# A change to a kernel

A Trainium2 kernel in Tile. Each change is traced through the code before it is run; then its result is given, and at the end why.

## The inputs

From the reference program:

~~~python
D_MODEL = 1024
BATCH = 1
SEQ = 256
DEPTH = 2
GRID_W = 64
CTX_LEN = 256
WIN_H = 8
WIN_W = 16
HD_A = 64
H_A = D_MODEL // 2 // HD_A
H_B = 4
DV_B = D_MODEL // 2 // H_B
DK_B = DV_B // 2
MLSTM_CHUNK = 64
HD_C = 128
H_C = D_MODEL // HD_C
KV_C = max(H_C // 4, 1)
Q_BLOCK = 128
ROPE_THETA = 10000.0
N_EXPERTS = 16
N_GROUPS = 4
EXP_PER_GROUP = N_EXPERTS // N_GROUPS
TOP_K = 2
D_FF_EXPERT = D_MODEL // 2
N_EVEN = (DEPTH + 1) // 2
N_ODD = DEPTH // 2
D_MIX = H_A * HD_A + H_B * DV_B
SIZES_EVEN = (H_A * HD_A, H_A * HD_A, H_A * HD_A,
              H_B * DK_B, H_B * DK_B, H_B * DV_B, H_B * DV_B, 4 * H_B)
D_IN_EVEN = sum(SIZES_EVEN)
SIZES_ODD = (H_C * HD_C, KV_C * HD_C, KV_C * HD_C)
D_IN_ODD = sum(SIZES_ODD)
EPS = 1e-6
NEG_BIG = -1e30
kernel_name = "hybrid_natten_mlstm_gqa_moe_prefix"
_drawn_inputs = setup_inputs
def setup_inputs(seed: int = 0) -> dict:
    key = jax.random.key(seed)
    ks = jax.random.split(key, 32)
    D = D_MODEL
    def nrm(k, shape, scale):
        return jax.random.normal(k, shape, jnp.float32) * scale
    i_b = nrm(ks[13], (N_EVEN, 2, H_B), 0.1)
    f_b = 3.0 + 3.0 * jax.random.uniform(ks[14], (N_EVEN, 2, H_B), jnp.float32)
    mlstm_gate_b = jnp.stack([i_b[:, 0], f_b[:, 0], i_b[:, 1], f_b[:, 1]], axis=1).reshape(N_EVEN, 4 * H_B)
    return {
        "x": nrm(ks[0], (BATCH, SEQ, D), 1.0),
        "c": nrm(ks[1], (BATCH, D), 1.0),
        "ctx": nrm(ks[2], (BATCH, CTX_LEN, D), 1.0),
        "c_ctx": nrm(ks[3], (D,), 1.0),
        "ada_w": nrm(ks[4], (DEPTH, D, 6 * D), 0.5 * D ** -0.5),
        "ada_b": nrm(ks[5], (DEPTH, 6 * D), 0.02),
        "norm_mix_g": 1.0 + nrm(ks[6], (DEPTH, D), 0.05),
        "norm_ffn_g": 1.0 + nrm(ks[7], (DEPTH, D), 0.05),
        "even_w_in": nrm(ks[8], (N_EVEN, D, D_IN_EVEN), D ** -0.5),
        "even_w_out": nrm(ks[9], (N_EVEN, D_MIX, D), D_MIX ** -0.5),
        "na_q_norm_g": 1.0 + nrm(ks[10], (N_EVEN, HD_A), 0.05),
        "na_k_norm_g": 1.0 + nrm(ks[11], (N_EVEN, HD_A), 0.05),
        "na_rpb": nrm(ks[12], (N_EVEN, H_A, 2 * WIN_H - 1, 2 * WIN_W - 1), 0.02),
        "mlstm_gate_b": mlstm_gate_b,
        "mlstm_norm_g": 1.0 + nrm(ks[15], (N_EVEN, H_B * DV_B), 0.05),
        "odd_w_in": nrm(ks[16], (N_ODD, D, D_IN_ODD), D ** -0.5),
        "odd_w_out": nrm(ks[17], (N_ODD, H_C * HD_C, D), (H_C * HD_C) ** -0.5),
        "gqa_q_norm_g": 1.0 + nrm(ks[18], (N_ODD, HD_C), 0.05),
        "gqa_k_norm_g": 1.0 + nrm(ks[19], (N_ODD, HD_C), 0.05),
        "router_w": nrm(ks[20], (D, N_EXPERTS), D ** -0.5),
        "router_b": nrm(ks[21], (N_EXPERTS,), 0.01),
        "exp_w1": nrm(ks[22], (DEPTH, N_EXPERTS, D, D_FF_EXPERT), D ** -0.5),
        "exp_w3": nrm(ks[23], (DEPTH, N_EXPERTS, D, D_FF_EXPERT), D ** -0.5),
        "exp_w2": nrm(ks[24], (DEPTH, N_EXPERTS, D_FF_EXPERT, D), D_FF_EXPERT ** -0.5),
    }
def setup_inputs(seed=0):
    import zlib
    import numpy as np
    out = dict(_drawn_inputs(seed))
    spreads = {}
    factors = {'na_q_norm_g': 8.0,
     'na_k_norm_g': 8.0,
     'na_rpb': 31.159,
     'mlstm_norm_g': 3.077,
     'gqa_q_norm_g': 8.0,
     'gqa_k_norm_g': 8.0}
    for name, (base, spread) in spreads.items():
        noise = np.random.default_rng([zlib.crc32(name.encode()), seed]).standard_normal(out[name].shape)
        drawn = base * np.exp(spread * noise) if base else spread * noise
        out[name] = __import__('jax').numpy.asarray(drawn.astype(out[name].dtype))
    for name, factor in factors.items():
        out[name] = (out[name] * factor).astype(out[name].dtype)
    return out
~~~

## The kernel

This version passes the check below. Parts that the changes do not touch are left out, as marked.

~~~python
import math
from contextlib import ExitStack
import concourse.bass as bass
import concourse.tile as tile
from concourse import mybir
F32 = mybir.dt.float32
F32R = mybir.dt.float32r
I32 = mybir.dt.int32
AF = mybir.ActivationFunctionType
OP = mybir.AluOpType
AX = mybir.AxisListType
PSUM = bass.MemoryType.PSUM
DRAM = bass.MemoryType.DRAM
P = 128
D = 1024
J = D // P
L = 256
S = 256
T = L + S
NB = T // P
H_A, HD_A = 8, 64
H_B, DK_B, DV_B = 4, 64, 128
H_C, HD_C, KV_C = 8, 128, 2
NE = 16
F = 512
EPS = 1e-6
NEG = -1e30
CAP, HALF = 128, 64
FAR = -3000.0
SMALL = (("c", (J, 2)), ("ada_b", (2, 6, J)), ("norm_mix", (2, J)), ("norm_ffn", (2, J)), ("na_q", (1,)), ("na_k", (1,)),
         ("mng", (H_B,)), ("gate_b", (1,)), ("rw", (J, 32)), ("rb", (NE,)), ("gqa", (2,)))
SMALLS = sum(math.prod(d) for _, d in SMALL)
CLR = 2
TA = 4
EARLY = [6,0,0,0,5,0,0,0]
BGA = [2]*4
BGM = [[0,1,0,1]]*4
RING3 = 4
DIRECT = 2
LOOPAT=1
LOOK1=4
A1T='a'
A1A=[2,2,2,2,1,0]
A1B=[0]*4
A1C=[2,1]*4
BGP=0
BGQ=0
# ... lines 48 to 54 stand in the diff
PBUF=3
YSB=2
ACB=1
AH1=0
# ... lines 59 to 65 stand in the diff
YT=11
# ... lines 67 to 73 stand in the diff
    with ctx:
        _model(tc, nc, ctx, A, out, dbg or {})
def _model(tc, nc, ctx, A, out, dbg):
    V, SC, PE, GP, SY = nc.vector, nc.scalar, nc.tensor, nc.gpsimd, nc.sync
    const = ctx.enter_context(tc.tile_pool(name="const", bufs=1, reuse_waits="tile"))
    ring = ctx.enter_context(tc.tile_pool(name="ring", bufs=RING1, reuse_waits="tile"))
    psum = ctx.enter_context(tc.tile_pool(name="psum", bufs=1, space=PSUM))
    dram = ctx.enter_context(tc.tile_pool(name="dram", bufs=1, space=DRAM))
    PB = {"a": 2, "t": 2, "o": 2, "pj": 1, "ad": 1}
    def pt_(shape, tag, dt=F32):
        return psum.tile(shape, dt, tag=tag, name=tag, bufs=PB[tag])
    def wt_(shape, tag, dt=F32):
        pool = cur["late"] if tag in cur.get("lt", ()) else cur["wk"]
        return pool.tile(shape, dt, tag=tag, name=tag, bufs=cur["wb"].get(tag, 1))
    cur = {}
    def dump(name, ap):
        if name in dbg:
            SY.dma_start(dbg[name], ap)
    rings = [ring] * RING1
    pinned = []
    def pin(d):
        if pinned and pinned[0] is nc.cur_bb:
            tc.add_manual_dep(d.ins, pinned[1], mybir.DependencyInfo(mybir.DependencyClass.NoSync, mybir.DependencyReason.DATA), reason="order")
        pinned[:] = [nc.cur_bb, d.ins.name]
    def slot_pool():
        rings.append(rings.pop(0))
        return rings[-1]
    def wslot():
        pool = slot_pool()
        return pool.tile([P, 2048], F32, tag="w", name="w")
    def wtile(src, a, c, pool=None, t=None):
        if t is None:
            t = (pool or slot_pool()).tile([P, 2048], F32, tag="w", name="w")
        t = t.rearrange("p (a c) -> p a c", a=a)
        pin(SY.dma_start(t, src))
        return t
    xst = ExitStack()
    xp = xst.enter_context(tc.tile_pool(name="xp", bufs=1, side="right", reuse_waits="tile"))
    XT = xp.tile([P, J, T], F32, name="XT")
    smt = const.tile([P, SMALLS], F32, name="smt")
    SY.dma_start(smt, A["smalls"])
    xsrc = A["xT"].rearrange("(j p) t -> p j t", p=P)
    SY.dma_start(XT, xsrc)
    small, at_ = {}, 0
    for name, dims in SMALL:
        n = math.prod(dims)
        t = smt[:, at_:at_ + n]
        if len(dims) > 1:
            ax = "abc"[:len(dims)]
            t = t.rearrange(f"p ({' '.join(ax)}) -> p {' '.join(ax)}", **dict(zip(ax, dims)))
        small[name] = t
        at_ += n
    jp = const.tile([P, P], F32, name="jp")
    GP.iota(jp, pattern=[[1, P]], base=0, channel_multiplier=-1, allow_small_or_imprecise_dtypes=True)
    slots = const.tile([P, P], F32, name="slots")
    GP.iota(slots, pattern=[[1, P]], base=0, channel_multiplier=0, allow_small_or_imprecise_dtypes=True)
    pidx = const.tile([P, 1], F32, name="pidx")
    GP.iota(pidx, pattern=[[0, 1]], base=0, channel_multiplier=1, allow_small_or_imprecise_dtypes=True)
    ident = const.tile([P, P], F32, name="ident")
    V.tensor_scalar(ident, jp, 0.0, None, op0=OP.is_equal)
    ones = const.tile([P, P], F32, name="ones")
    V.memset(ones, 1.0)
    pcol = const.tile([P, NB], F32, name="pcol")
    for b in range(NB):
        V.tensor_scalar(pcol[:, b:b + 1], pidx, float(b * P - 2 * T), None, op0=OP.add)
    home = const.tile([P, 1], F32, name="home")
    V.tensor_scalar(home, pidx, float(2 * T), None, op0=OP.add)
    sl = const.tile([P, J, 32], F32, name="sl")
    V.memset(sl, 0.0)
    SC.activation(sl[:, :, 0:2], small["c"], AF.Silu)
    tri = const.tile([P, P], F32, name="tri")
    V.tensor_scalar(tri, jp, 0.0, None, op0=OP.is_gt)
    maskf = const.tile([P, P], F32, name="maskf")
    V.tensor_scalar(maskf, jp, 0.0, NEG, op0=OP.is_lt, op1=OP.mult)
# ... lines 148 to 154 left out
    def rsqrt(dst, src, mul, shape):
# ... lines 156 to 159 left out
        for _ in range(3):
# ... lines 161 to 166 left out
    def turned(quads, n, tag="t"):
        qs = wt_([P, T], "y")[:, 0:n]
        V.tensor_copy(qs, quads)
# ... lines 170 to 173 left out
    def token_rstd():
        quads = pt_([P, T], "a")
        for j in range(J):
            square_sum(quads, j, "y")
        return rstd_of(quads)
    def square_sum(quads, j, tag, held=None):
        sq = wt_([P, T], tag)
        SC.activation(sq, XT[:, j, :], AF.Square)
        todo = {j: sq}
        if held is not None:
            held[j] = sq
            todo = dict(held) if len(held) == 4 else {}
        side_by_side((quads, i % 4, ones[:, 0:32], q, i < 4, i >= 4) for i, q in todo.items())
        if todo and held:
            held.clear()
# ... lines 189 to 194 left out
    def rstd_of(quads):
        n, nb = T, NB
        tp = turned(quads, n)
# ... lines 198 to 227 left out
    def splitw(w, eng=V):
        a, b = w.shape[1:] if len(w.shape) == 3 else (1, w.shape[1])
        both = []
        for tag in ("hi", "lo"):
            t = wt_([P, 1024], tag, F32R)[:, 0:a * b]
            both.append(t.rearrange("p (a b) -> p a b", a=a) if len(w.shape) == 3 else t)
        hi, lo = both
        SC.copy(hi, w)
        eng.tensor_tensor(lo, w, hi.bitcast(F32), op=OP.subtract)
        return hi, lo
# ... lines 238 to 374 left out
        V.tensor_copy(ctl[:, NX:NX + 1], inc[0:1, NE - 1:NE])
        return ext, inc
    def block_list(pool, ext, inc, cap, step, y):
        lst, num = y[:, NX * NE:(NE + 3) * NX].rearrange("p (t x) -> p t x", t=3), pool.tile([1, NX], I32, name="num")
        le = y[:, 0:NX * NE].rearrange("p (x e) -> p x e", e=NE)
        sq_ = [P, NX, NE]
        V.tensor_tensor(le, inc[:, None, :].to_broadcast(sq_), slots[:, 0:NX, None].to_broadcast(sq_), op=OP.is_le)
        V.tensor_reduce(lst[:, 0, :], le, axis=AX.X, op=OP.add)
        V.tensor_tensor(le, le, ext[:, None, :].to_broadcast(sq_), op=OP.mult)
        V.tensor_reduce(lst[:, 1, :], le, axis=AX.X, op=OP.add)
        V.tensor_tensor(lst[:, 2, :], slots[:, 0:NX], lst[:, 1, :], op=OP.subtract)
        V.tensor_tensor(le, slots[:, None, 0:NE].to_broadcast(sq_), lst[:, 0, :, None].to_broadcast(sq_), op=OP.is_equal)
        V.tensor_tensor(le, le, cap[:, None, :].to_broadcast(sq_), op=OP.mult)
        V.tensor_reduce(lst[:, 1, :], le, axis=AX.X, op=OP.add)
        V.scalar_tensor_tensor(lst[:, 2, :], lst[:, 2, :], float(step), lst[:, 1, :], op0=OP.mult, op1=OP.add)
        V.tensor_scalar(lst[:, 0, :], lst[:, 0, :], float(NE - 1), None, op0=OP.min)
        V.tensor_copy(num, lst[0:1, 0, :])
        return lst, num
    def experts(l):
        return (A["exp_w1"][l].rearrange("e (p j) f -> e p j f", p=P),
                A["exp_w3"][l].rearrange("e (p j) f -> e p j f", p=P),
                A["exp_w2"][l].rearrange("e (p j) d -> e p j d", p=P))
    below = const.tile([P, 4, 4], F32, name="below")
    V.tensor_tensor(below, slots[:, None, 0:4].to_broadcast([P, 4, 4]), slots[:, 0:4, None].to_broadcast([P, 4, 4]), op=OP.is_lt)
    V.tensor_scalar(below, below, -1.2e-38, None, op0=OP.mult)
    BIG = 6
    BLOCKS = [(0,), (1,), (8, 9), (2,), (3,), (10, 11), (4,), (5,), (12, 13), (6,), (7,), (14, 15)]
    class Stream:
        def __init__(self):
            self.w, self.ctl, self.reg, self.loaded = experts(0), None, {}, {}
            up = lambda i: [(l, x, q) for x in range(2) for q in range(2) for l in BLOCKS[i]]
            down = lambda i: [(l, 2, q) for q in range(2) for l in BLOCKS[i]]
            self.todo = [k for i in range(FIX) for k in up(i)] + [k for i in range(FIX) for k in down(i)]
            for i in range(FIX, len(BLOCKS) + 1):
                self.todo += (up(i) if i < len(BLOCKS) else []) + (down(i - 1) if i > FIX else [])
        def load(self):
            l, x, q = self.todo.pop(0)
            w = self.w[x]
            if l < FIX:
                src = w[l]
            else:
                if l not in self.reg:
                    c = NX + 1 + l
                    self.reg[l] = nc.values_load(self.ctl[0:1, c:c + 1], engines=[mybir.EngineType.SP], min_val=0, max_val=NE - 1)
                src = w[bass.ds(self.reg[l], 1)].rearrange("o p j f -> p (o j) f")
            m = 4 if x < 2 else 2
            self.loaded[l, x, q] = wtile(src[:, m * q:m * q + m, :], m, 2048 // m)
        def take(self, *key):
            while key not in self.loaded:
                self.load()
            return self.loaded[key]
    def moe_rows(finish, shift, rows, yacc, fst, st, rt, ahead1, stream):
        yr = None
        n, nb = T, NB
        w1, w3, w2 = experts(0)
        halves = {}
        def put_row(b, i, tp, r, shift):
            if i == 0:
                halves[b] = wt_([P, D], "xg")
            half = halves_of(halves[b], i)
            if i:
                V.scalar_tensor_tensor(half, tp, r, shift, op0=OP.mult, op1=OP.add)
                SY.dma_start(rows[b * P:(b + 1) * P, :], halves[b])
            else:
                SC.activation(half, tp, AF.Copy, scale=r)
                GP.tensor_tensor(half, half, shift, op=OP.add)
        cn = pt_([P, NE], "pj")
        def counts(msk):
            for b in range(nb):
                PE.matmul(cn, lhsT=ones, rhs=msk[:, b, :], start=(b == 0), stop=(b == nb - 1))
        pos, wts, turn_ = finish(rt, put_row, *shift, counts)
        bg(99)
        fst.close()
        cur["late"] = st.enter_context(tc.tile_pool(name="late0", bufs=1, side="right", reuse_waits="tile"))
# ... lines 449 to 456 stand in the diff
            m = pos.shape[-1]
            SC.copy(aux[:, :, :, 1], wts)
            V.tensor_tensor(aux[:, :, :, 2], wts, aux[:, :, :, 1].bitcast(F32), op=OP.subtract)
            V.tensor_tensor(aux[:, :, :, 0], pcol[:, :, None].to_broadcast([P, nb, m]), pos, op=OP.subtract)
        put_aux(aux[:, :, 0:FIX], pos[:, :, 0:FIX], wts[:, :, 0:FIX])
        V.tensor_scalar(aux[:, :, 0:FIX, 3], turn_[:, :, 0:FIX], float(T), None, op0=OP.mult)
        IDX, IDX2, WE, XG, XH, XL, H13, AC, AH, AL, BACK, Y = ({} for _ in range(12))
        is_small = lambda i: len(BLOCKS[i]) == 2
        def parts():
            for i in range(len(BLOCKS) + 1):
                if i < len(BLOCKS):
                    if is_small(i):
                        yield None
                    else:
                        for x in range(2):
                            for q in range(4):
                                w = stream.take(BLOCKS[i][0], x, q // 2)
                                yield splitw(w[:, 2 * (q % 2):2 * (q % 2) + 2, :], GP if i == 0 and x == 0 and q < PRE else V)
                if i:
                    if is_small(i - 1):
                        yield None
                    else:
                        for q in range(4):
                            yield splitw(stream.take(BLOCKS[i - 1][0], 2, q // 2)[:, q % 2, :])
        ahead, source = [], parts()
        def part():
            while len(ahead) <= LOOK and None not in ahead:
                ahead.append(next(source, None))
            return ahead.pop(0)
        def one_hot(i):
            ls = BLOCKS[i]
            m = len(ls)
            src = (pos if i < FIX else lpos)[:, :, ls[0]:ls[0] + m, None]
            oh = wt_([P, nb, P], "oh", F32R)
            V.tensor_tensor(oh.rearrange("p b (l r) -> p b l r", l=m), slots[:, None, None, 0:P // m].to_broadcast([P, nb, m, P // m]),
                            src.to_broadcast([P, nb, m, P // m]), op=OP.is_equal)
            return oh
        def slot_rows(oh, auxcol, idx, we, m=1):
            tb = pt_([P, 4 * m], "ad")
            for b in range(nb):
                PE.matmul(tb, lhsT=oh[:, b], rhs=auxcol(b), start=(b == 0), stop=(b == nb - 1))
            for i in range(m):
                s = slice(P // m * i, P // m * (i + 1))
                V.tensor_scalar(idx[s], tb[s, 4 * i:4 * i + 1], home[s], None, op0=OP.add)
                V.tensor_reduce(we[s], tb[s, 4 * i + 1:4 * i + 3], axis=AX.X, op=OP.add)
            return tb
        def way_back(ohs, back):
            bp = pt_([P, T], "pj")
            for b in range(nb):
                PE.transpose(bp[:, b * P:(b + 1) * P], ohs[:, b].bitcast(F32), ident)
            SC.copy(back, bp)
        def gather(idx):
            xg = wt_([P, D], "xg")
            GP.indirect_dma_start(out=xg, out_offset=None, in_=rows[:, :],
                                  in_offset=bass.IndirectOffsetOnAxis(ap=idx[:, :1], axis=0), bounds_check=T - 1, oob_is_err=False)
            return xg
        def scatter(ys, idx):
            GP.indirect_dma_start(out=yacc[:, :], out_offset=bass.IndirectOffsetOnAxis(ap=idx[:, :1], axis=0),
                                  in_=ys, in_offset=None, bounds_check=2 * T - 1, oob_is_err=False)
        def table(i):
            l, m = BLOCKS[i][0], len(BLOCKS[i])
            IDX[i], WE[i] = wt_([P, 1], "idx", I32), wt_([P, 1], "we")
            oh = one_hot(i)
            tb = slot_rows(oh, lambda b: aux[:, b, l:l + m, :], IDX[i], WE[i], m)
            if i not in DIR:
                IDX2[i] = wt_([P, 1], "idx2", I32)
                for k in range(m):
                    s = slice(P // m * k, P // m * (k + 1))
                    V.tensor_tensor(IDX2[i][s], tb[s, 4 * k + 3:4 * k + 4], IDX[i][s], op=OP.add)
            if i:
                XG[i] = gather(IDX[i])
            return oh
        def x_split(i, h, xt):
            s = slice(4 * h, 4 * h + 4)
# ... lines 531 to 561 left out
        def up(i):
            H13[i] = []
            for x in range(2):
                h_ = pt_([P, F], "o")
                H13[i].append(h_)
                if is_small(i):
                    if x == 0:
                        assert part() is None
                    for q in range(2):
                        ws = [stream.take(l, x, q) for l in BLOCKS[i]]
                        for k in range(4):
                            two_halves(h_, XH[i][:, 4 * q + k, :], [w[:, k, :] for w in ws], q + k == 0, 4 * q + k == J - 1)
                    continue
                for kk in range(4):
                    hi, lo = part()
                    for k in (2 * kk, 2 * kk + 1):
                        PE.matmul(h_, lhsT=XH[i][:, k, :], rhs=hi[:, k % 2, :], start=(k == 0), stop=False)
                        PE.matmul(h_, lhsT=XH[i][:, k, :], rhs=lo[:, k % 2, :], start=False, stop=False)
                        PE.matmul(h_, lhsT=XL[i][:, k, :], rhs=hi[:, k % 2, :], start=False, stop=(k == J - 1))
        def silu_product(ac, h1, h3):
            chunks = lambda t: t.rearrange("p (q k) -> p k q", k=4)
            a = ac.rearrange("p (k q) -> p k q", k=4)
            SC.activation(a, chunks(h1), AF.Silu)
            V.tensor_tensor(a, a, chunks(h3), op=OP.mult)
        def gated(i):
            AC[i] = wt_([P, F], "ac")
            silu_product(AC[i], *H13[i])
        def a_turn(i):
            at = pt_([P, 4, P], "pj")
            for k in range(4):
                PE.transpose(at[:, k, :], AC[i][:, k * P:(k + 1) * P], ident)
            if is_small(i):
                AH[i] = wt_([P, 4, P], "ah")
                SC.copy(AH[i], at)
                return
            AH[i], AL[i] = wt_([P, 4, P], "ah", F32R), wt_([P, 4, P], "al", F32R)
            SC.copy(AH[i], at)
            V.tensor_tensor(AL[i], at, AH[i].bitcast(F32), op=OP.subtract)
        DIR = range(len(BLOCKS) - DIRECT, len(BLOCKS))
        def down_(i):
            yp = [pt_([P, 512], "t") for _ in range(2)]
            if is_small(i):
                assert part() is None
            for k in range(4):
                if is_small(i):
                    ws = [stream.take(l, 2, k // 2)[:, k % 2, :] for l in BLOCKS[i]]
                else:
                    hi, lo = part()
                for c in range(2):
                    s = slice(c * 512, (c + 1) * 512)
                    if is_small(i):
                        two_halves(yp[c], AH[i][:, k, :], [w[:, s] for w in ws], k == 0, k == 3)
                        continue
                    PE.matmul(yp[c], lhsT=AH[i][:, k, :], rhs=hi[:, s], start=(k == 0), stop=False)
                    PE.matmul(yp[c], lhsT=AH[i][:, k, :], rhs=lo[:, s], start=False, stop=False)
                    PE.matmul(yp[c], lhsT=AL[i][:, k, :], rhs=hi[:, s], start=False, stop=(k == 3))
                yield
            if i in DIR:
                Y[i] = wt_([P, D], "ys" if i < DIR[-1] else "xh", F32R), wt_([P, D], "xg", F32R)
                for c in range(2):
                    yh, yl = (y[:, c * 512:(c + 1) * 512] for y in Y[i])
                    SC.activation(yh, yp[c], AF.Copy, scale=WE[i])
                    V.scalar_tensor_tensor(yl, yp[c], WE[i], yh.bitcast(F32), op0=OP.mult, op1=OP.subtract)
            else:
                ys = wt_([P, D], "ys")
                for c in range(2):
                    SC.activation(ys[:, c * 512:(c + 1) * 512], yp[c], AF.Copy, scale=WE[i])
                scatter(ys, IDX2[i])
            yield
        def residual0(j, ps):
            for m in range(2):
                s = slice(m * L, (m + 1) * L)
                V.scalar_tensor_tensor(XT[:, j, s], ps[:, s], mod[0][:, 5, j, m:m + 1], XT[:, j, s], op0=OP.mult, op1=OP.add)
        oh0 = table(0)
        nx = NX
        ctl = rt.tile([1, nx + 1 + NE], I32, name="ctl")
        stream.ctl = ctl
        space = rt.tile([P, (DYN + 3) * DYN], F32, name="space")
        rank, perm = ranked(cn, wt_([P, F], "ac"), space, ((FIX, 0, DYN),), ctl)
        cap = rt.tile([P, NE], F32, name="cap")
        V.memset(cap, float(CAP))
# ... lines 643 to 648 stand in the diff
        todo = nc.values_load(ctl[0:1, nx:nx + 1], min_val=0, max_val=nx)
        est = ExitStack()
        fb = est.enter_context(tc.tile_pool(name="fb0", bufs=1, reuse_waits="tile"))
        with tc.For_i(0, todo, 1) as it:
            lst, num = block_list(fb, ext, inc, cap, CAP, wt_([P, T], "y"))
            e = nc.values_load(num[0:1, bass.ds(it, 1)], min_val=0, max_val=NE - 1)
            off = fb.tile([P, 1], F32, name="off")
            V.tensor_copy(off, lst[:, 2, bass.ds(it, 1)])
            px = fb.tile([P, nb], F32, name="px")
            V.tensor_copy(px, pos[:, :, bass.ds(e, 1)].rearrange("p b o -> p (b o)"))
            V.tensor_scalar(px, px, off, None, op0=OP.subtract)
            wx = fb.tile([P, nb], F32, name="wx0")
            V.tensor_copy(wx, wts[:, :, bass.ds(e, 1)].rearrange("p b o -> p (b o)"))
            axx = fb.tile([P, nb, 1, 4], F32R, name="axx")
            V.memset(axx.bitcast(F32), 0.0)
            put_aux(axx, px[:, :, None], wx[:, :, None])
            idx, we = fb.tile([P, 1], I32, name="idxf"), fb.tile([P, 1], F32, name="wef")
            ohs = wt_([P, nb, P], "oh", F32R)
            V.tensor_tensor(ohs, slots[:, None, :].to_broadcast([P, nb, P]), px[:, :, None].to_broadcast([P, nb, P]), op=OP.is_equal)
            slot_rows(ohs, lambda b: axx[:, b, 0, :], idx, we)
            xg = gather(idx)
            back = wt_([P, T], "y")
            way_back(ohs, back)
            xs = wt_([P, D], "xg").rearrange("p (j r) -> p j r", j=J)
            for i in range(2):
                xt = pt_([P, 4, P], "a")
                for j in range(4):
                    PE.transpose(xt[:, j, :], xg[:, (4 * i + j) * P:(4 * i + j + 1) * P], ident)
                V.tensor_copy(xs[:, 4 * i:4 * i + 4], xt)
            hh = []
            for wsrc in (w1, w3):
                src = wsrc[bass.ds(e, 1)].rearrange("o p j f -> p (o j) f")
                h_ = pt_([P, F], "o")
                hh.append(h_)
                for kk in range(4):
                    w = wt_([P, 1024], "ys").rearrange("p (a b) -> p a b", a=2)
                    SY.dma_start(w, src[:, 2 * kk:2 * kk + 2, :])
                    for i in range(2):
                        k = 2 * kk + i
                        PE.matmul(h_, lhsT=xs[:, k, :], rhs=w[:, i, :], start=(k == 0), stop=(k == J - 1))
            ac = wt_([P, F], "ac")
            silu_product(ac, *hh)
            at = pt_([P, 4, P], "pj")
            for k in range(4):
                PE.transpose(at[:, k, :], ac[:, k * P:(k + 1) * P], ident)
            as_ = wt_([P, 4, P], "ah")
            V.tensor_copy(as_, at)
            src = w2[bass.ds(e, 1)].rearrange("o p j d -> p (o j) d")
            yp = [pt_([P, 512], "t") for _ in range(2)]
            for k in range(4):
                w = wt_([P, D], "ys")
                SY.dma_start(w, src[:, k, :])
                for c in range(2):
                    PE.matmul(yp[c], lhsT=as_[:, k, :], rhs=w[:, c * 512:(c + 1) * 512],
                              start=(k == 0), stop=(k == 3))
            ys = wt_([P, D], "ys")
            SC.activation(ys[:, 0:512], yp[0], AF.Copy, scale=we)
            V.tensor_scalar(ys[:, 512:], yp[1], we, None, op0=OP.mult)
            for j in range(J):
                o = pt_([P, T], "a")
                PE.matmul(o, lhsT=ys[:, j * P:(j + 1) * P], rhs=back, start=True, stop=True)
                residual0(j, o)
        est.close()
        table(1)
        y = wt_([P, T], "y")
        code = y[:, 2 * DYN * DYN:][:, 0:nb * NE].rearrange("p (b e) -> p b e", b=nb)
        V.scalar_tensor_tensor(code, turn_, 1024.0, pos, op0=OP.mult, op1=OP.add)
        for dst, src in ((lpos, code), (lwts, wts)):
            for b in range(0, nb, 2):
                t = y[:, 0:2 * DYN * DYN].rearrange("p (b r e) -> p b r e", b=2, r=DYN)
                for i in range(2):
                    V.tensor_tensor(t[:, i], perm, src[:, b + i, None, FIX:].to_broadcast([P, DYN, DYN]), op=OP.mult)
                V.tensor_reduce(dst[:, b:b + 2, FIX:], t, axis=AX.X, op=OP.add)
        with tc.issue_after(turned0.ins):
            lp, second = lpos[:, :, FIX:], aux[:, :, FIX:, 3]
            V.tensor_scalar(second, lp, 1024.0, float(T), op0=OP.is_ge, op1=OP.mult)
            V.scalar_tensor_tensor(lp, second.bitcast(F32), -1024.0 / T, lp, op0=OP.mult, op1=OP.add)
            put_aux(aux[:, :, FIX:], lp, lwts[:, :, FIX:])
            second = aux[:, :, FIX + BIG:, 0].rearrange("p b (i l) -> p b i l", l=2)[:, :, :, 1]
            V.tensor_scalar(second, second.bitcast(F32), float(-HALF), None, op0=OP.add)
            for _ in range(PRE, LOOK + 1):
                ahead.append(next(source))
            for i in range(2, LEAD):
                table(i)
        n_ = len(BLOCKS)
        for i in range(n_ + 1):
            if i < n_:
                up(i)
            if i + 1 < n_:
                x_turn(i + 1)
            if i == n_ - 1:
                backs = wt_([P, 2, T], "xg", F32R)
                for d in DIR:
                    BACK[d] = backs[:, DIR[-1] - d, :]
                    way_back(one_hot(d), BACK[d])
            if i == n_:
                while stream.todo:
                    stream.load()
                ahead1(AH1)
                yr = [wslot().rearrange("p (a c) -> p a c", a=2) for _ in range(4)]
                for b in (0, 2, 1, 3):
                    pin(SY.dma_start(yr[b], yacc[b * 2 * P:(b + 1) * 2 * P, :].rearrange("(a p) c -> p a c", p=P)))
                ahead1(6)
            dn = down_(i - 1) if i else iter(())
            next(dn, None)
            if i < n_:
                gated(i)
            next(dn, None)
            next(dn, None)
            if i < n_:
                a_turn(i)
            next(dn, None)
            next(dn, None)
            if i + LEAD < n_:
                table(i + LEAD)
        for b in range(2):
            for a in range(2):
                V.tensor_tensor(yr[b][:, a], yr[b][:, a], yr[2 + b][:, a], op=OP.add)
        acc = {}
        def put_back(j, es, first, last):
            for e in es:
                for y in Y[e]:
                    PE.matmul(acc[j], lhsT=y[:, j * P:(j + 1) * P], rhs=BACK[e], start=first, stop=last and y is Y[e][1],
                              skip_group_check=True)
                    first = False
        def sums(j):
            for b in range(nb):
                PE.matmul(acc[j][:, b * P:(b + 1) * P], lhsT=yr[b // 2][:, b % 2, j * P:(j + 1) * P], rhs=ident,
                          start=False, stop=b == nb - 1, skip_group_check=True)
        quads, held = pt_([P, T], "ad"), {}
        tags = ("a", "a", "o", "o", "pj", "t", "t", "a")
        for j0, j1 in ((0, 6), (6, 8)):
            for j in range(j0, j1):
                acc[j] = pt_([P, T], tags[j])
                put_back(j, DIR[:-1], True, False)
            for j in range(j0, j1):
                put_back(j, DIR[-1:], False, False)
# ... lines 786 to 792 stand in the diff
        w1, w3, w2 = experts(1)
        r_hi = rowp.tile([P, nb, D], F32R, name="r_hi")
        r_lo = rowp.tile([P, nb, D], F32R, name="r_lo")
        def put_row(b, i, tp, r, shift):
            t = wt_([P, F], "ac").rearrange("p (k q) -> p k q", k=J)
            hi, lo = halves_of(r_hi[:, b], i), halves_of(r_lo[:, b], i)
            V.scalar_tensor_tensor(t, tp, r, shift, op0=OP.mult, op1=OP.add)
            SC.copy(hi, t)
            GP.tensor_tensor(lo, t, hi.bitcast(F32), op=OP.subtract)
        cn = pt_([P, NE], "ad")
        def counts(msk):
            for b in range(nb):
                PE.matmul(cn, lhsT=ones, rhs=msk[:, b, :], start=(b == 0), stop=(b == nb - 1))
        pos, wts, _ = finish(rt, put_row, *shift, counts)
        fst.close()
        fb = fst.enter_context(tc.tile_pool(name="fb1", bufs=1, reuse_waits="tile"))
        if RING4:
            ring4 = fst.enter_context(tc.tile_pool(name="ring4", bufs=RING4, reuse_waits="tile"))
            rings.extend([ring4] * RING4)
        acc = [pt_([P, 2, S], t) for t in ("a", "a", "t", "t")]
        for t in acc:
            PE.matmul(t, lhsT=zero, rhs=zero[:, None, :].to_broadcast([P, 4, P]), start=True, stop=False, skip_group_check=True)
        QUART = HALF // 2
        MED = 5
        LAST = FIX + 1 + MED
        SMALL0 = LAST + 1
        LANES = SMALL0 + DYN - 1 - MED
        GROUPS = [(0, 1), (9, 10), (2, 3), (11, 12), (4, 5), (13, 14), (6, 7), (15, 16), (LAST,)]
        OH, X = {}, {}
        def pick(src, *parts):
            total = sum(len(ps) * width for ps, width in parts)
            ohs = wt_([P, nb, 4 * HALF], "oh", F32R)[:, :, 0:total]
            x = wt_([P, J, 4 * HALF], "x")[:, :, 0:total]
            at_ = 0
            for ps, width in parts:
                m = len(ps)
                oh = ohs[:, :, at_:at_ + m * width].rearrange("p b (l r) -> p b l r", r=width)
                V.tensor_tensor(oh, slots[:, None, None, 0:width].to_broadcast([P, nb, m, width]),
                                src[:, :, ps[0]:ps[-1] + 1, None].to_broadcast([P, nb, m, width]), op=OP.is_equal)
                for i, p in enumerate(ps):
                    OH[p], X[p] = (oh, i), x[:, :, at_ + i * width:at_ + (i + 1) * width]
                at_ += m * width
            yield from picked(ohs, x, total)
        def picked(oh, x, cols):
            nj = 1 << (512 // cols).bit_length() - 1
            for q in range(J // nj):
                xt = pt_([P, nj, cols], "pj")
                for jj in range(nj):
                    j = nj * q + jj
                    for b in range(nb):
                        for r in (r_hi, r_lo):
                            PE.matmul(xt[:, jj], lhsT=r[:, b, j * P:(j + 1) * P], rhs=oh[:, b],
                                      start=(b == 0 and r is r_hi), stop=(b == nb - 1 and r is r_lo))
                SC.copy(x[:, nj * q:nj * q + nj], xt)
                yield
        def up(hs, xs, load):
            for half in range(2):
                ws = [load(), load()]
                for h, x in zip(hs, xs):
                    for i in range(4):
                        k = 4 * half + i
                        for c in range(2):
                            PE.matmul(h[64 * c:64 * c + 64, :], lhsT=x[:, k, :], rhs=ws[c][:, i, :],
                                      start=(k == 0), stop=(k == J - 1))
        def up_small(h, xs, load):
            for half in range(2):
                ws = [[load(), load()] for _ in xs]
                for i in range(4):
                    k = 4 * half + i
                    side_by_side((h, 2 * c + e, xs[e][:, k, :], ws[e][c][:, i, :], k == 0, k == J - 1)
                                 for e in range(2) for c in range(2))
        def gated(h):
            ac = wt_([P, F], "ac")
            chunks = lambda t: t.rearrange("p (q k) -> p k q", k=4)
            a = ac[64:128].rearrange("p (k q) -> p k q", k=4)
# ... lines 868 to 879 left out
        def down_pair(both, load, shared):
            y = [pt_([P, 512], "o") for _ in range(2)]
            ws = {(q, i): load() for q in range(2) for i in range(2 - shared)}
# ... lines 883 to 889 left out
        def down_small(a, load):
            y = pt_([P, 512], "o")
            for q in range(2):
                ws = [load() for _ in range(2)]
# ... lines 894 to 897 left out
        def down_one(a, load):
            y = pt_([P, 512], "o")
            for q in range(2):
                w = load()
# ... lines 902 to 950 left out
        tiles, early = pass_tiles(), []
        load = lambda: early.pop(0) if early else wtile(*next(tiles))
        srcs = [next(tiles) for _ in range(12)]
# ... lines 954 to 980 left out
        for _ in first:
# ... lines 982 to 1024 left out
        def further():
            todo = nc.values_load(ctl[0:1, nx:nx + 1], min_val=0, max_val=nx)
            with tc.For_i(0, todo, 1) as it:
# ... lines 1028 to 1039 left out
                for _ in picked(oh, x, HALF):
# ... lines 1041 to 1056 left out
                load = lambda: wtile(*srcs.pop(0))
                h = pt_([P, F], "o")
                up([h], [x], load)
                y = down_one(a_turn(gated(h)), load)
# ... lines 1061 to 1069 left out
        for es in GROUPS:
# ... lines 1071 to 1074 left out
            elif shared:
                hs = [pt_([P, F], "o") for _ in es]
                up(hs, [X[e] for e in es], load)
                acs = [gated(h) for h in hs]
                put_back(*prev, False)
            else:
                for e in es[0:1] if small else es:
                    h = pt_([P, F], "o")
                    if small:
                        up_small(h, [X[e] for e in es], load)
                    else:
                        up([h], [X[e]], load)
# ... lines 1087 to 1089 left out
            if es == GROUPS[-2]:
                h = pt_([P, F], "o")
                up([h], [X[LAST]], load)
# ... lines 1093 to 1096 left out
            for _ in range(before):
                next(picks)
            if len(es) == 2:
                if not small:
                    ats.append(a_turn(acs[1]))
                ys = [down_small(ats[0], load)] if small else down_pair(ats, load, shared)
                for _ in range(after):
                    next(picks)
                prev = (*weighted(ys, we), backs)
        for c in range(2):
            w, y = load(), pt_([P, 256], "o")
# ... lines 1108 to 1129 left out
    qz = [zp.tile([P, 2, T], F32, tag="qz", name="qz", bufs=5) for _ in range(4)]
    oa_hi, oa_lo = {}, {}
    mqz = [zp.tile([P, T], F32, tag="mqz", name="mqz", bufs=H_B) for _ in range(H_B)]
    mo = [zp.tile([P, T], F32, tag="mo", name="mo", bufs=H_B) for _ in range(H_B)]
    wk = m0.enter_context(tc.tile_pool(name="wk", bufs=2, reuse_waits="tile"))
    cur.update(wk=wk, wb={"hi": 2, "lo": 2, "y": 3, "p": 3, "mx": 4, "sm": 4, "rd": 4, "rn": 2})
    rstd = token_rstd()
    for _ in ada_group(0, 0):
# ... lines 1138 to 1169 left out
    at = ExitStack()
# ... lines 1171 to 1175 left out
    def mm3(ps, hi, lo, xhi, xlo, first, last, flip=False):
        f = (lambda a, b, **k: PE.matmul(ps, lhsT=b, rhs=a, **k)) if flip else (lambda a, b, **k: PE.matmul(ps, lhsT=a, rhs=b, **k))
        f(hi, xhi, start=first, stop=False)
        f(lo, xhi, start=False, stop=False)
        f(hi, xlo, start=False, stop=last)
    first = [pt_([P, T], t) for t in ("pj", "o")]
    for k in range(J):
        for ps, (hi, lo) in zip(first, parts):
            mm3(ps, hi[:, k, :], lo[:, k, :], h_hi[k], h_lo[k], k == 0, k == J - 1)
    def proj_fm(w, m, tag="pj"):
        hi, lo = splitw(w[:, :, m * P:(m + 1) * P])
        ps = pt_([P, T], tag)
        for k in range(J):
            mm3(ps, hi[:, k, :], lo[:, k, :], h_hi[k], h_lo[k], k == 0, k == J - 1)
        return ps
    def proj_tm(c0, put):
        ps = [pt_([P, 512], t) for t in ("pj", "o", "a", "o")]
        for kk in range(4):
# ... lines 1194 to 1196 left out
            hi, lo = splitw(w[:, i0:i0 + 2, :])
            for i in range(2):
                k = 2 * kk + i
                for b in range(NB):
                    s = slice(b * P, (b + 1) * P)
                    mm3(ps[b], hi[:, i, :], lo[:, i, :], h_hi[k][:, s], h_lo[k][:, s], k == 0, k == J - 1, flip=True)
# ... lines 1203 to 1209 left out
    def bg(n):
        for _ in range(n):
# ... lines 1212 to 1214 left out
    for c, r in enumerate((rq, rk)):
        quads, sqs = pt_([P, T], "a"), []
# ... lines 1217 to 1232 left out
        side_by_side((quads, m, hsel, sq, True, True) for m, sq in enumerate(sqs))
        tp = turned(quads, T)
# ... lines 1235 to 1246 left out
    def attention(pr):
        nb_ = ap.tile([P, 2, 6, 64], F32, tag="nab", name="nab", bufs=2)
        SY.dma_start(nb_, A["nabias"][:, 2 * pr:2 * pr + 2])
        for lat in range(2):
            nk = 4 if lat else 2
            pT = [ap.tile([P, 4, 256], F32, tag="pT", name="pT", bufs=2) for _ in range(2)]
# ... lines 1253 to 1292 left out
    def gates():
        wg = wt_([P, J, 16], "wg")
        SY.dma_start(wg, w_in[:, :, 3072:3088])
        ghi, glo = (wt_([P, J * P], t, F32R).rearrange("p (j c) -> p j c", j=J) for t in ("hi", "lo"))
        V.memset(ghi.bitcast(F32), 0.0)
        V.memset(glo.bitcast(F32), 0.0)
        for r in range(2):
            src = wg.rearrange("p j (r fi x) -> p j r fi x", r=2, fi=2)[:, :, r]
            hi, lo = (t.rearrange("p j (fi r x) -> p j r fi x", fi=2, r=2)[:, :, r, :, 0:4] for t in (ghi, glo))
            SC.copy(hi, src)
            V.tensor_tensor(lo, src, hi.bitcast(F32), op=OP.subtract)
# ... lines 1304 to 1370 left out
    for pr in range(4):
# ... lines 1372 to 1375 left out
        for _ in range(2):
            next(filler, None)
            bg(BGA[pr])
    for _ in filler:
# ... lines 1380 to 1468 left out
    def out_part(xs, k0, nk, tags):
        for m in range(J):
# ... lines 1471 to 1473 left out
            hi, lo = splitw(w[:, :, m * P - c0:m * P - c0 + P])
            ps = pt_([P, T], tags[m % len(tags)])
            for k in range(nk):
                mm3(ps, hi[:, k, :], lo[:, k, :], *xs(k), k == 0, k == nk - 1)
# ... lines 1478 to 1500 left out
    rings[R2AT:R2AT] = [more.enter_context(tc.tile_pool(name="ring2", bufs=RING2, side="right", reuse_waits="tile"))] * RING2
# ... lines 1502 to 1509 left out
    for j, _ in enumerate(parts_[6]):
# ... lines 1511 to 1514 left out
        for _ in range(EARLY[j]):
            stream0.load()
    m0.close()
    st = ExitStack()
    rt = st.enter_context(tc.tile_pool(name="rt0", bufs=1, reuse_waits="tile"))
    wk = st.enter_context(tc.tile_pool(name="ew0", bufs=2, reuse_waits="tile"))
    cur.update(wk=wk, wb={"y": 1, "xg": 4, "xh": XHB, "xl": XHB, "ys": YSB, "hi": HLB, "lo": HLB, "oh": 2, "ah": 2, "al": 2, "ac": ACB, "idx": 6, "idx2": 6, "we": 6},
# ... lines 1522 to 1527 left out
    quads = moe_rows(finish, shift_, rows, yacc, fst, st, rt, ahead1, stream0)
# ... lines 1529 to 1531 left out
    ring2 = ctx.enter_context(tc.tile_pool(name="ring2b", bufs=RINGB, side="right", reuse_waits="tile"))
# ... lines 1533 to 1535 left out
    cur.update(wk=wk, lt=(), wb={"hi": 2, "lo": 2, "x": XB, "y": 2, "sq": SQB, "p": PBUF, "mx": 4, "sm": 4, "pT": 2})
# ... lines 1537 to 1549 left out
    def normed(m):
        for j in range(J):
            x, y = (wt_([P, L], "x") for _ in range(2))
# ... lines 1553 to 1559 left out
    q1 = [c1.tile([P, S], F32, tag="q1", name="q1", bufs=H_C) for _ in range(H_C)]
# ... lines 1561 to 1566 left out
    def head(hi, lo, dst, g, t0, tag):
        n = T - t0
        ps = pt_([P, n], tag)
        for k in range(J):
            mm3(ps, hi[:, k, :], lo[:, k, :], h_hi[k][:, t0:], h_lo[k][:, t0:], k == 0, k == J - 1)
# ... lines 1572 to 1585 left out
    def heads(todo, tags, other=iter(())):
# ... lines 1587 to 1596 left out
        for i, h in enumerate(todo):
# ... lines 1598 to 1605 left out
            for _ in range(4):
# ... lines 1607 to 1615 left out
    def values():
        w = first_w[1280]
        ps = [pt_([P, 256], t) for t in ("pj", "o", "ad", "o")]
        for half in range(2):
            hi, lo = splitw(w[:, 4 * half:4 * half + 4, :])
            for i in range(4):
                k = 4 * half + i
                for b in range(NB):
                    s = slice(b * P, (b + 1) * P)
                    mm3(ps[b], hi[:, i, :], lo[:, i, :], h_hi[k][:, s], h_lo[k][:, s], k == 0, k == J - 1, flip=True)
# ... lines 1626 to 1652 left out
    def out_half1(k0):
        for c in range(2):
            w = wtile(w_out1[:, k0:k0 + 4, c * 512:(c + 1) * 512], 4, 512)
            for m in range(4):
                hi, lo = splitw(w[:, :, m * P:(m + 1) * P])
                ps = pt_([P, S], ("pj", "o")[m % 2] if k0 else "pj")
                for k in range(4):
                    mm3(ps, hi[:, k, :], lo[:, k, :], o_hi[k0 + k], o_lo[:, k0 + k, :], k == 0, k == 3)
# ... lines 1661 to 1666 left out
    rstd = rstd_of(quads)
    for _ in normed(1):
        pass
    for i, _ in enumerate(front):
# ... lines 1671 to 1682 left out
    for _ in qs:
# ... lines 1684 to 1698 left out
    *_, shift = moe_shift(1, 1, frp, "pj", B2)
# ... lines 1700 to 1702 left out
    for j, _ in enumerate(out_half1(4)):
# ... lines 1704 to 1706 left out
    rt = st.enter_context(tc.tile_pool(name="rt1", bufs=1, reuse_waits="tile"))
# ... lines 1708 to 1777 left out
~~~

## The check

Each version is built for the chip and then run in the instruction-level simulator with its race detector on. The run must end, and the outputs must be finite and agree with the reference within bounds. A version can fail by a data race, a semaphore race, a deadlock, NaN or inf, wrong values, a read of memory that it has not written, or a refusal by the build. The simulator fills memory that was never written with NaN and refuses most reads of bytes that still belong to an earlier tile. Tile gives a tile its slot at its first write; tiles of one tag take their slots in the order in which the code first writes them, while other ready work may be reordered; a deadlock over slots is found when the kernel is built. The race detector takes semaphore waits and drains, with what follows from them, as order. Queue order serves between TensorE's matmuls and transposes, except in the row-tile case below; on another engine it does not order a compute instruction's write after an earlier compute instruction's read, whatever the distance. It also counts as data races, when nothing orders them, two engines on one PSUM bank and 32-partition quadrant, reads included; two matmuls from different row tiles of one tiling mode into one bank and quadrant; and two Pool instructions in which different Q7 cores both read or both write the same 16 partitions, the cores being counted from each operand's start partition. A wait on an engine's compute instruction covers its earlier compute instructions. Most reads of SBUF or PSUM bytes last written under another tensor's name are refused, padding included.

## Change 1, to the kernel above

~~~diff
--- before.py
+++ after.py
@@ -48,7 +48,7 @@
 PRE=2
 YS=1
 ADP=[0]*8
-RINGX=1
+RINGX=2
 PIN=1
 XB=4
 SQB=2
@@ -59,7 +59,7 @@
 XHB=1
 RINGB=3
 R2AT=1
-HLB=4
+HLB=3
 OHP=0
 RING4=2
 XS=7
@@ -67,7 +67,7 @@
 R3AT=9
 LEAD=4
 PSP=()
-RING1, RING2, LOOK = 6, 5, 3
+RING1, RING2, LOOK = 6, 5, 2
 def model(tc, A, out, dbg=None):
     nc = tc.nc
     ctx = ExitStack()
@@ -449,8 +449,7 @@
         if RINGX:
             ringx = st.enter_context(tc.tile_pool(name="ringx", bufs=RINGX, side="right", reuse_waits="tile"))
             rings[:0] = [ringx] * RINGX
-            for _ in range(RINGX):
-                stream.load()
+            stream.load()
         aux = rt.tile([P, nb, NE, 4], F32R, name="aux")
         lpos, lwts = rt.tile([P, nb, NE], F32, name="lpos"), rt.tile([P, nb, NE], F32, name="lwts")
         def put_aux(aux, pos, wts):
@@ -643,6 +642,8 @@
         V.tensor_scalar(cap[:, FIX:], rank, BIG - 0.5, float(CAP - HALF), op0=OP.is_lt, op1=OP.mult)
         V.tensor_scalar(cap[:, FIX:], cap[:, FIX:], float(HALF), None, op0=OP.add)
         ext, inc = blocks_beyond(rt, cn, cap, CAP, n, ctl)
+        for _ in range(RINGX - 1):
+            stream.load()
         turned0 = x_first(oh0)
         for _ in range(PRE):
             ahead.append(next(source))
@@ -786,7 +787,7 @@
             for j in range(j0, j1):
                 sums(j)
                 residual0(j, acc[j])
-                square_sum(quads, j, "hi", held)
+                square_sum(quads, j, ("hi", "lo")[j % 2], held)
         return quads
     def moe_chip(finish, shift, fst, rt, rowp):
         n, nb = S, S // P
~~~

### Trace

1. Hunks in order.
   - `RINGX` 1→2: pool `ringx` gets two 2048×4 = 8 KiB slots, and two entries go to the front of `rings`.
   - `HLB` 4→3: tags `hi` and `lo` of `ew0` lose one 4 KiB buffer each.
   - `LOOK` 3→2: depth of `ahead` in `part()`.
   - After the pool opens, one `stream.load()` remains.
   - After `blocks_beyond`, `RINGX - 1` = 1 further load is added.
   - `square_sum` at the end of `moe_rows` alternates `hi` and `lo`, [128, 512] F32.

2. Space. `ringx` adds 8192 bytes per partition. `HLB` removes 4096 from `hi` and 4096 from `lo`, also 8192. `ew0` opens before `ringx`, so while both are open the total equals the passing one. Before `ringx` opens it is 8 KiB smaller. Whether the tags sit in `ew0` or `late0` does not alter the sum. No growth.

3. Which load does the second `ringx` slot get? `code` needs 2·DYN² + 64 columns within 512, and `BLOCKS[2]` is (8, 9), which forces FIX = 2 and DYN = 14. `todo` then begins up(0) 4, up(1) 4, down(0) 2, down(1) 2: twelve fixed loads. `EARLY` issues 6 + 5 = 11. The load kept at the pool is number 12, (1, 2, 1), which needs no table. Number 13 is (8, 0, 0), with l ≥ FIX, and goes through `nc.values_load(self.ctl[0:1, c:c + 1], ...)`.

4. Is `ctl` ready there? `stream.ctl = ctl` stands before `ranked(..., ctl)` and `blocks_beyond(..., ctl)`, and the new load follows both. At the old site `self.ctl` would still be None, so the move is needed. The cell is c = NX + 1 + 8, inside the width NX + 1 + NE. The body of `ranked` is left out. Between the new place and the first dynamic load of the old version, the printed code writes no `ctl` cell. The cell is therefore filled by one of the two calls above, short of an unseen line, as in `x_first`. Tile tracks that write against the register read.

5. The register now lives across `tc.For_i`: `self.reg[8]` is loaded before it and serves five later loads of expert 8. `values_load` gives a value rather than a bare register that the kernel rewrites, and the loop's `e` is a separate `values_load`. One more live SP register is small next to the 14 that the stream gathers. Nothing printed clobbers it.

6. Does the loop disturb the new weight tile? The body takes weights from `wt_([P, 1024], "ys")` and never calls `slot_pool`, so the second `ringx` slot stays put. `pin` adds its edge only if `pinned[0] is nc.cur_bb`, and the loop body makes no `pin` call, so no such order edge enters the loop. SP stalls on `ctl` at this load, and `todo` right after needs `ctl` as well. The row stores that `table(0)` gathers were issued earlier. No cycle forms through SP.

7. `hi`/`lo` with three slots. Initially PRE = 2 parts are appended, then `range(PRE, LOOK + 1)` = range(2, 3) adds one: three live. First `part()`: length 3 is not ≤ 2, nothing is appended, and item 0 is popped with two left. `up` writes its matmuls. Second call: length 2, so part 3 is split into the slot of part 0, whose matmuls are already in the code. A middle trip in `down_` is the same: each popped pair is consumed before the `yield`, and the next `part()` comes after. Three slots suffice for two ahead plus one in use. Four items live at once would have needed `HLB` 4, so the pair of constants is consistent.

8. Can the smaller depth misalign the `None` markers? `while len(ahead) <= LOOK and None not in ahead` changes only how far it looks. Pops keep source order, so `assert part() is None` sees the same items. At the end `parts()` itself yields None for the small block (14, 15). Nothing shifts.

9. Ring reuse. Rings now hold 6 + 5 + 2 = 13. For up(2), loads 13 to 20 evict at most load 7, which up(0) and up(1) consumed. Load 24 of up(3) evicts 11, a down(1) quarter; `parts()` yields down(1) before up(3). The last, down(11), comes at `i == n_` and evicts loads of blocks already emitted. One more slot only relaxes these waits.

10. `yr` and `ahead1(6)`. Experts make 96 loads, 85 after the insertion, so the four `wslot()` calls fall at another rotation, 85 mod 13 = 7 against 85 mod 12 = 1. More `yr` tiles may therefore lie in `ring`. `ahead1` loads queued behind them may wait for `sums`, but `sums` needs only `yr`, `ident` and `acc`, none of which is behind those SP DMAs. The body of `ahead1` and the rebuild of `rings` are left out. `ringx` is a local of `moe_rows`, so the printed lines show no count of one relied on outside.

11. `square_sum`. `held` gathers j = 0..3: hi, lo, hi, lo, two slots per tag out of three. At j = 3 `side_by_side` consumes all four and `held` clears. Then 4 (hi, the third slot) and 5 (lo) are held; after the second range 6 takes a freed hi and 7 a freed lo, and the group of four is consumed. Keeping `hi` alone would have held four in three slots and locked; the alternation closes that. Each `sq` is written whole by `SC.activation(sq, ...)` before its read. Both tags are F32-width SBUF, so 2 KiB fits in 4 KiB and the operands stay legal. The last splits in those tags were consumed by `down_`, emitted earlier.

12. Weighing. No certain fault appears. The riskiest new access is the early read of `ctl` for expert 8; its placement after `blocks_beyond(rt, cn, cap, CAP, n, ctl)` closes it. The next is four held squares on three slots, closed by `("hi", "lo")[j % 2]`. Residual doubt rests on the left-out `ahead1` and ring rebuild. The forecast is a pass.

Verdict before the run: it passes the check (chance of passing: 82 in 100).

### Result

The version passed the check.

## Why change 1 passed

A near version deadlocked:

~~~text
DeadlockException: Deadlock detected!
Tile hi_5785 (needed by I-5786, InstActivation from kernel.py::181) is waiting for a slot of tag 'hi' (without tag= or offset=, a tile's tag is its name) of pool 'ew0' (bufs=3); all of that tag's slots are held by hi_5761, hi_5769, hi_5777.
Tile w_6116 (needed by I-6117, InstDMACopy from kernel.py::108) is waiting for a slot of tag 'w' (without tag= or offset=, a tile's tag is its name) of pool 'ring2b' (bufs=3); all of that tag's slots are held by w_6034, w_6040, w_6110.
If the tiles on a line above must be live at the same time, raise bufs= for their tag or give some of them another tag.
  line 1775, in kernel: with _tile.TileContext(nc) as tc:
~~~

From that version to this one:

~~~diff
--- before.py
+++ after.py
@@ -788,5 +788,5 @@
                 sums(j)
                 residual0(j, acc[j])
-                square_sum(quads, j, "hi", held)
+                square_sum(quads, j, ("hi", "lo")[j % 2], held)
         return quads
     def moe_chip(finish, shift, fst, rt, rowp):
~~~

The riskiest place is the last loop of `moe_rows`, where `square_sum(quads, j, ..., held)` keeps each square in `held` until `len(held) == 4` and only then emits the `side_by_side` matmuls that read them. With `HLB=3` each of `hi` and `lo` has three slots.

The passing line `("hi", "lo")[j % 2]` puts squares 0 and 2 in `hi`, 1 and 3 in `lo`, so two slots of each tag cover the group of four.

The near version passed `"hi"` for all four. Its message fits: `hi_5785`, needed by an InstActivation (likely `SC.activation(sq, XT[:, j, :], AF.Square)` at j = 3), waits while `hi_5761`, `hi_5769` and `hi_5777` hold all three slots. Their readers stand behind the matmul that reads this fourth square, since `side_by_side` issues that one first, so no slot can be freed. The waiting `w_6116` of `ring2b` is likely a consequence further on.

The passing kernel before the change also used `"hi"` alone; there `HLB=4` supplied the fourth slot. The deciding rule comes from the code, confirmed by the message: tiles live together under one tag must not outnumber its `bufs`. The shallower `LOOK = 2` is matched too: two pairs ahead plus one in use fill three slots.

The trace in hindsight. The forecast was right. Step 11 decided it: it counted four held squares against three slots and named the lock that `hi` alone would cause, which is the near version's deadlock. Step 7 did the same for `LOOK` and the split pairs.

Two details in the trace are false, and neither bears on the verdict. Step 6 says that `table(0)` gathers the stored rows, but `if i: XG[i] = gather(IDX[i])` skips the gather for block 0, and the first printed gathers come later, in the loop body and `table(1)`. Step 9 calls load 11 a quarter of down(1), but key (1, 2, 0) holds two of the four row groups, which is a half.

Recounted: 4 + 4 + 2 + 2 = 12 fixed loads, 6 + 5 = 11 early ones, 96 − 11 = 85 later ones, with 85 mod 13 = 7.

Steps 4 and 10 leaned on the left-out bodies of `ranked`, `x_first` and `ahead1` and on the rebuild of `rings`, and said so. The pass settles those doubts for the checker: the early `ctl` read, the register kept across the loop, and the rotated rings raised no fault. A chip run is not run.

To carry over. When a change lowers the `bufs` of a tag, count every other user of that tag that holds tiles across loop trips before their readers are emitted, as `held` does here with four squares, and not only the user the change was made for.
